# A change to a kernel

A Trainium2 kernel in Tile for eight cores. Each change is traced through the code before it is run; then its result is given, and at the end why.

## The inputs

From the reference program:

~~~python
D_MODEL = 1024
BATCH = 1
SEQ = 512
DEPTH = 2
DEC_BATCH = 1
DEC_SEQ = 256
PAST_LEN = 128
ATT_HEADS = 4
ATT_QK_DIM = 64
ATT_V_DIM = 128
ATT_WIDTH = ATT_HEADS * ATT_V_DIM
LSTM_HEADS = 4
LSTM_QK_DIM = 64
LSTM_V_DIM = 128
LSTM_WIDTH = LSTM_HEADS * LSTM_V_DIM
MIX_WIDTH = ATT_WIDTH + LSTM_WIDTH
N_GATES = 4 * LSTM_HEADS
COL_WIDTHS = (ATT_HEADS * 2 * ATT_QK_DIM,
              ATT_HEADS * 2 * ATT_QK_DIM,
              ATT_WIDTH,
              LSTM_HEADS * LSTM_QK_DIM,
              LSTM_HEADS * LSTM_QK_DIM,
              LSTM_WIDTH,
              LSTM_WIDTH,
              N_GATES)
IN_WIDTH = 512 + 512 + 512 + 256 + 256 + 512 + 512 + 16
V_COLS = ((1024, 1536), (2048, 2560))
D_FF = 2816
CONV_WIDTH = 3
Q_BLOCK = 128
CHUNK = 128
ALPHA = (2 * DEPTH) ** 0.25
BETA = (8 * DEPTH) ** -0.25
EPS = 1e-5
kernel_name = "hybrid_diffattn_mlstm_encoder"
_drawn_inputs = setup_float32
def setup_float32(seed: int = 0) -> dict:
    key = jax.random.key(0)
    ks = jax.random.split(key, 20)
    f32 = jnp.float32
    nrm = lambda k, shape: jax.random.normal(k, shape, f32)
    col = jnp.arange(IN_WIDTH)
    v_mask = ((col >= V_COLS[0][0]) & (col < V_COLS[0][1])) | ((col >= V_COLS[1][0]) & (col < V_COLS[1][1]))
    col_scale = jnp.where(v_mask, BETA, 1.0).astype(f32)
    w_in = nrm(ks[2], (DEPTH, D_MODEL, IN_WIDTH)) * (D_MODEL ** -0.5) * col_scale
    f_off = jnp.linspace(3.0, 6.0, LSTM_HEADS, dtype=f32)
    zero_h = jnp.zeros((LSTM_HEADS,), f32)
    gate_off = jnp.concatenate([zero_h, f_off, zero_h, f_off])
    gate_bias = gate_off + 0.1 * nrm(ks[3], (DEPTH, N_GATES))
    return {
        "x_prompt": nrm(ks[0], (BATCH, SEQ, D_MODEL)),
        "x_sample": nrm(ks[1], (DEC_BATCH, DEC_SEQ, D_MODEL)),
        "w_in": w_in,
        "gate_bias": gate_bias,
        "lam_q1": 0.1 * nrm(ks[4], (DEPTH, ATT_QK_DIM)),
        "lam_k1": 0.1 * nrm(ks[5], (DEPTH, ATT_QK_DIM)),
        "lam_q2": 0.1 * nrm(ks[6], (DEPTH, ATT_QK_DIM)),
        "lam_k2": 0.1 * nrm(ks[7], (DEPTH, ATT_QK_DIM)),
        "att_norm_g": 1.0 + 0.02 * nrm(ks[8], (DEPTH, ATT_WIDTH)),
        "lstm_norm_g": 1.0 + 0.02 * nrm(ks[9], (DEPTH, LSTM_WIDTH)),
        "w_out": nrm(ks[10], (DEPTH, MIX_WIDTH, D_MODEL)) * (MIX_WIDTH ** -0.5) * BETA,
        "ln1_g": 1.0 + 0.02 * nrm(ks[11], (DEPTH, D_MODEL)),
        "ln1_b": 0.02 * nrm(ks[12], (DEPTH, D_MODEL)),
        "w_gu": nrm(ks[13], (DEPTH, D_MODEL, 2 * D_FF)) * (D_MODEL ** -0.5) * BETA,
        "conv_w": nrm(ks[14], (DEPTH, CONV_WIDTH, D_FF)) * (CONV_WIDTH ** -0.5),
        "conv_b": 0.02 * nrm(ks[15], (DEPTH, D_FF)),
        "w_down": nrm(ks[16], (DEPTH, D_FF, D_MODEL)) * (D_FF ** -0.5) * BETA,
        "ln2_g": 1.0 + 0.02 * nrm(ks[17], (DEPTH, D_MODEL)),
        "ln2_b": 0.02 * nrm(ks[18], (DEPTH, D_MODEL)),
    }
def setup_float32(seed=0):
    import zlib
    import numpy as np
    out = dict(_drawn_inputs(seed))
    spreads = {}
    factors = {'lam_q1': 4.501,
     'lam_q2': 2.992,
     'lam_k2': 2.793,
     'att_norm_g': 8.0,
     'lstm_norm_g': 8.0,
     'conv_b': 8.0}
    for name, (base, spread) in spreads.items():
        noise = np.random.default_rng([zlib.crc32(name.encode()), seed]).standard_normal(out[name].shape)
        drawn = base * np.exp(spread * noise) if base else spread * noise
        out[name] = __import__('jax').numpy.asarray(drawn.astype(out[name].dtype))
    for name, factor in factors.items():
        out[name] = (out[name] * factor).astype(out[name].dtype)
    return out
def setup_inputs():
    return {k: jnp.asarray(v).astype(jnp.bfloat16) for k, v in setup_float32(0).items()}
~~~

## The kernel

This version passes the check below. Parts that the changes do not touch are left out, as marked.

~~~python
import math
import numpy as np
import concourse.bass as bass
from concourse import mybir
BF = mybir.dt.bfloat16
F32 = mybir.dt.float32
I32 = mybir.dt.int32
ACT = mybir.ActivationFunctionType
OP = mybir.AluOpType
AX = mybir.AxisListType
NCORES = 8
GROUPS = [list(range(NCORES))]
D = 1024
KD = 8
DEPTH = 2
FFC = 352
ALPHA = (2 * DEPTH) ** 0.25
EPS = 1e-5
NEG = -1.0e30
SEQS = {"A": 512, "B": 256}
FBLK = ((0, 128), (128, 128), (256, 96))
TOEP = 896
NSC = 48
# ... lines 24 to 29 left out
def _tables():
# ... lines 31 to 33 left out
    big = np.zeros((NCORES * 128, 2 * TOEP), np.float32)
    small = np.zeros((NCORES * 128, NSC), np.float32)
    blocks = [(0, b) for b in range(4)] + [(1, b) for b in range(2)]
    for pid in range(NCORES):
# ... lines 38 to 42 left out
        small[rows, 0] = j
        small[rows, 1] = 1 - j
# ... lines 45 to 51 left out
    ident = np.eye(128, dtype=np.float32)
    return big, small, ident
def kernel(tc, ins, outs):
    nc = tc.nc
    big_np, small_np, ident_np = _tables()
    big_t = nc.inline_tensor(big_np, name="tab_big")
    small_t = nc.inline_tensor(small_np, name="tab_small")
    ident_t = nc.inline_tensor(ident_np, name="tab_ident")
    pid = nc.sync.partition_id()
    pidg = nc.gpsimd.partition_id()
    hid = nc.sync.snap(pid // 2)
    from contextlib import ExitStack
    with ExitStack() as es:
        cst = es.enter_context(tc.sbuf_pool(name="cst", bufs=1))
# ... lines 66 to 68 left out
        sp = es.enter_context(tc.sbuf_pool(name="sp", bufs=2))
        pp = es.enter_context(tc.psum_pool(name="pp", bufs=3))
        loads = []
        def load(out, in_, eng=None, chain=True):
            ins_ = (eng or nc.sync).dma_start(out=out, in_=in_)
            if chain:
                if len(loads) >= 3:
                    tc.add_manual_dep(
                        ins_.ins,
                        loads[-3].ins.name,
                        mybir.DependencyInfo(mybir.DependencyClass.Sync, mybir.DependencyReason.DATA),
                        reason="pace the loads",
                    )
                loads.append(ins_)
            return ins_
# ... lines 84 to 104 stand in the diff
            lo = wp.tile([128, KD, 512], BF, name="wlo")
            load(lo[:], ins["w_in"][l].rearrange("(k p) f -> p k f", p=128)[:, :, 2560:3072])
            wo = wp.tile([128, KD, D], BF, name="wo", tag="wo")
            src = ins["w_out"][l].rearrange("(k p) f -> p k f", p=128)
            for q in range(4):
                load(wo[:, 2 * q : 2 * q + 2, :], src[:, 2 * q : 2 * q + 2, :])
            gu = wp.tile([128, KD, 2 * FFC], BF, name="wgu")
            src = ins["w_gu"][l].rearrange("(k p) f -> p k f", p=128)
            for q in range(2):
                load(gu[:, 4 * q : 4 * q + 4, 0:FFC], src[:, 4 * q : 4 * q + 4, bass.ds(pid * FFC, FFC)])
                load(gu[:, 4 * q : 4 * q + 4, FFC:], src[:, 4 * q : 4 * q + 4, bass.ds(2816 + pid * FFC, FFC)])
            r.update(wlo=lo, wo=wo, wgu=gu)
            return r
        def load_down(l):
            wdn = wd.tile([128, NCORES, 3, D], BF, name="wdn", tag="wdn")
            for r in range(NCORES):
                rows = ins["w_down"][l][r * FFC : (r + 1) * FFC]
                load(wdn[:, r, 0:2, :], rows[0:256].rearrange("(b p) f -> p b f", p=128))
                load(wdn[0:96, r, 2, :], rows[256:352])
            return dict(wdn=wdn)
# ... lines 125 to 141 stand in the diff
            load(vec[2 * i : 2 * i + 2, :], ins[nm][:, :])
        load(vec[8:10, 0:512], ins["att_norm_g"][:, :])
        load(vec[10:12, 0:512], ins["lstm_norm_g"][:, :])
# ... lines 145 to 169 stand in the diff
        nc.vector.memset(onesb[:], 1.0)
        ones6 = cst.tile([6, 128], F32, name="ones6")
# ... lines 172 to 183 stand in the diff
        nc.vector.memset(convT[:], 0.0)
        nc.vector.tensor_copy(convT[:, 0:2, :], cps[:, 0:2, :])
        nc.vector.tensor_copy(convT[0:96, 2, :], cps[0:96, 2, :])
        ones1 = cst.tile([128, 1], BF, name="ones1")
        nc.vector.memset(ones1[:], 1.0)
        lprod = cst.tile([128, 2, 128], F32, name="lprod")
        nc.vector.tensor_tensor(out=lprod[:], in0=lamv[:, 0:4:2, :], in1=lamv[:, 1:4:2, :], op=OP.mult)
        lsum = cst.tile([128, 2, 2], F32, name="lsum")
        nc.vector.tensor_reduce(
            out=lsum[:], in_=lprod[:].rearrange("p a (l d) -> p a l d", l=2), axis=AX.X, op=OP.add
        )
        lexp = cst.tile([128, 2, 2], F32, name="lexp")
        nc.scalar.activation(lexp[:], lsum[:], ACT.Exp)
        lam = cst.tile([128, 2], F32, name="lam")
        nc.vector.tensor_tensor(out=lam[:], in0=lexp[:, 0, :], in1=lexp[:, 1, :], op=OP.subtract)
        coef = cst.tile([128, 2], F32, name="coef")
        gain = cst.tile([128, 2, 2, 4], F32, name="gain")
        for l in range(DEPTH):
            li = 0.8 - 0.6 * math.exp(-0.3 * l)
            nc.vector.tensor_scalar(
                out=coef[:, l : l + 1], in0=lam[:, l : l + 1], scalar1=li, scalar2=-1.0, op0=OP.add, op1=OP.mult
            )
            nc.vector.scalar_tensor_tensor(
                out=coef[:, l : l + 1], in0=coef[:, l : l + 1], scalar=dsc, in1=dinv, op0=OP.mult, op1=OP.add
            )
# ... lines 209 to 215 stand in the diff
            for q in range(2):
                nc.vector.tensor_tensor(
                    out=gtmp[:], in0=gbias[:, l * 16 : l * 16 + 16], in1=small[:, 2 + 16 * q : 18 + 16 * q], op=OP.mult
                )
                nc.vector.tensor_reduce(out=gb[:, l, q : q + 1], in_=gtmp[:], axis=AX.X, op=OP.add)
        evy = {}
        xf = {}
        xb = {}
        for s in ("A", "B"):
# ... lines 225 to 231 stand in the diff
                nc.vector.tensor_copy(evy[s][:, 0:half, b * 128 : b * 128 + 128], tps[:, 0:half, :])
                nc.scalar.copy(evy[s][:, half:, b * 128 : b * 128 + 128], tps[:, half:, :])
# ... lines 234 to 240 stand in the diff
                nc.vector.tensor_copy(xf[s][:], ops[:])
                xb[s] = sp.tile([128, KD, tl], BF, name=f"xb{s}")
                nc.vector.tensor_copy(xb[s][:], xf[s][:])
        def gate_weights(l):
            w = wt[l]
            for q in range(2):
                t = sp.tile([128, KD, 16], F32, name="gwt", bufs=1)
                nc.vector.tensor_tensor(
                    out=t[:],
                    in0=w["wg"][:],
                    in1=small[:, 2 + 16 * q : 18 + 16 * q].unsqueeze(1).to_broadcast([128, KD, 16]),
                    op=OP.mult,
                )
                r = sp.tile([128, KD], F32, name="gwr", bufs=1)
# ... lines 255 to 347 stand in the diff
            tl = n // NCORES
            st = state[s]
            pT = sp.tile([128, nb, n], BF, name=f"pT{s}", tag=f"pT{s}", bufs=2)
            for qb in range(nb):
                ps = pp.tile([128, 512], F32, name="sc", tag="sc", bufs=2)
                nc.tensor.matmul(ps[:, 0:n], st["qT"][0:64, qb * 128 : qb * 128 + 128], st["kT"][0:64, :], start=True, stop=True)
                nt = sp.tile([128, 512], F32, name="a_nt", tag="tf", bufs=6)
                mx = sp.tile([128, 1], F32, name="a_mx")
                o = 384 - 128 * qb
                nc.vector.tensor_tensor_reduce(
                    out=nt[:, 0:n], in0=ps[:, 0:n], in1=alibi[:, o : o + n], scale=-1.0, scalar=1.0e30,
                    op0=OP.add, op1=OP.min, accum_out=mx[:],
                )
                p = sp.tile([128, 512], BF, name="a_p", bufs=2)
                sm = sp.tile([128, 1], F32, name="a_sm")
                nc.scalar.activation(p[:, 0:n], nt[:, 0:n], ACT.Exp, scale=-1.0, bias=mx[:], accum_out=sm[:])
                rc = sp.tile([128, 1], F32, name="a_rc")
                nc.vector.reciprocal(rc[:], sm[:])
# ... lines 366 to 372 stand in the diff
                eng(pT[:, :, qb * 128 : qb * 128 + 128], tp[:, 0:nb, :])
            ops = pp.tile([128, 512], F32, name="mm")
            for kb in range(nb):
                nc.tensor.matmul(ops[:, 0:n], st["v"][:, kb, 0:128], pT[:, kb, :], start=kb == 0, stop=kb == nb - 1)
            nc.scalar.copy(send[:, :, 0, :], ops[:, 0:n].rearrange("p (r t) -> p r t", t=tl))
        def mlstm(l, s, send):
# ... lines 379 to 390 stand in the diff
            for sb in range(nb):
                ps = pp.tile([128, 512], F32, name="sc", tag="sc", bufs=2)
                nc.tensor.matmul(
                    ps[:, 0:n], st["kT"][64:128, sb * 128 : sb * 128 + 128], st["qT"][64:128, :], start=True, stop=True
                )
                t = sp.tile([128, 512], F32, name="m_t", tag="tf", bufs=6)
# ... lines 397 to 405 stand in the diff
                    nc.tensor.matmul(
                        den[:, jb : jb + 1], sq[:, sb, jb * 128 : jb * 128 + 128], ones1[:], start=sb == 0, stop=sb == nb - 1
                    )
            for jb in range(nb):
                for sb in range(nb):
                    nc.tensor.matmul(
                        num[:, jb, :], sq[:, sb, jb * 128 : jb * 128 + 128], st["v"][:, sb, 128:256], start=sb == 0, stop=sb == nb - 1
# ... lines 413 to 425 stand in the diff
        def alltoall(dst, src):
            with tc.collective(replica_groups=GROUPS, shared_outs=[dst], sems=1) as cc:
                (recv,) = cc.sems
                inc = cc.remote_dma_broadcast_einops(dst, src, remote_sem=recv, rearrange="R p S f -> S p R f")
# ... lines 430 to 435 left out
        def mix_send(l, s):
            tl = SEQS[s] // NCORES
            send = sp.tile([128, NCORES, 2, tl], BF, name=f"msend{s}", bufs=1)
            attention(l, s, send)
            mlstm(l, s, send)
            got = sp.tile([128, NCORES, 2, tl], BF, name=f"mgot{s}", bufs=1)
            alltoall(got[:].rearrange("p r a t -> p r (a t)"), send[:].rearrange("p r a t -> p r (a t)"))
            state[s]["got"] = got
        def ogate(l, s):
            tl = SEQS[s] // NCORES
            ps = pp.tile([128, 4, tl], F32, name="ogp", tag="mm")
            for h in range(4):
                for k in range(KD):
                    nc.tensor.matmul(
                        ps[:, h, :], wt[l]["wlo"][:, k, h * 128 : h * 128 + 128], xb[s][:, k, :], start=k == 0, stop=k == KD - 1
# ... lines 451 to 511 stand in the diff
            tl = SEQS[s] // NCORES
            ev = sp.tile([128, KD, SEQS[s]], BF, name=f"evy{s}", bufs=1)
            allgather(ev[:], xb[s][:], "R p k t -> S p k (R t)")
            evy[s] = ev
        def out_proj(l, s):
            tl = SEQS[s] // NCORES
            got = state[s]["got"]
            gv = got[:].rearrange("p (h j) a t -> p h j (a t)", j=2)
            x = sp.tile([128, 4, 2 * tl], F32, name=f"hx{s}", tag=f"w2{s}", bufs=3)
            nc.vector.tensor_tensor(out=x[:], in0=gv[:, :, 0, :], in1=gv[:, :, 1, :], op=OP.add)
# ... lines 522 to 540 stand in the diff
                in0=x[:].rearrange("p h (a t) -> p h a t", a=2),
                in1=r[:, 0 : 8 * tl].rearrange("p (h a t) -> p h a t", h=4, a=2),
                op=OP.mult,
            )
            yp = pp.tile([128, KD, tl], F32, name="yp", tag="mm")
            mv = mx[:].rearrange("p a h t -> p (a h) t")
            for dk in range(KD):
                for k in range(KD):
# ... lines 549 to 557 stand in the diff
            tl = n // NCORES
            ev = evy[s]
            w = wt[l]["wgu"]
            send = sp.tile([128, NCORES, 3, tl], BF, name=f"fsend{s}", bufs=1)
            nc.gpsimd.memset(send[96:128, :, 2, :], 0.0)
            for i, (o, m) in enumerate(FBLK):
                gp = pp.tile([128, 512], F32, name="mm")
                for k in range(KD):
                    nc.tensor.matmul(gp[0:m, 0:n], w[:, k, o : o + m], ev[:, k, :], start=k == 0, stop=k == KD - 1)
                c = sp.tile([128, 512], F32, name="f_c", tag="tf", bufs=6)
                nc.scalar.activation(
                    c[0:m, 0:n], gp[0:m, 0:n], ACT.Identity,
                    scale=convT[0:m, i, 3 * l + 1 : 3 * l + 2], bias=convT[0:m, i, 6 + l : 7 + l],
                )
                nc.vector.scalar_tensor_tensor(
                    out=c[0:m, 1:n], in0=gp[0:m, 0 : n - 1], scalar=convT[0:m, i, 3 * l : 3 * l + 1], in1=c[0:m, 1:n],
                    op0=OP.mult, op1=OP.add,
# ... lines 575 to 581 left out
                upp = pp.tile([128, 512], F32, name="mm")
# ... lines 583 to 586 left out
                nc.vector.tensor_tensor(
# ... lines 588 to 590 left out
                    op=OP.mult,
                )
            got = sp.tile([128, NCORES, 3, tl], BF, name=f"fgot{s}", bufs=1)
            alltoall(got[:].rearrange("p r a t -> p r (a t)"), send[:].rearrange("p r a t -> p r (a t)"))
            state[s]["fgot"] = got
        def ffn_down(l, s):
            tl = SEQS[s] // NCORES
            got = state[s]["fgot"]
            w = wt[l]["wdn"]
            yp = pp.tile([128, KD, tl], F32, name="yp", tag="mm")
            for dk in range(KD):
                i = 0
                for r in range(NCORES):
                    for b, (o, m) in enumerate(FBLK):
                        nc.tensor.matmul(
                            yp[:, dk, :], w[0:m, r, b, dk * 128 : dk * 128 + 128], got[0:m, r, b, :],
# ... lines 607 to 618 stand in the diff
            nc.vector.tensor_copy(o[:], op[0:tl].rearrange("t k d -> t (k d)"))
            pool, tag = (wp, "wo") if s == "A" else (wd, "wdn")
            al = pool.tile([tl, NCORES, D], BF, name=f"fall{s}", tag=tag)
            allgather(al[:], o[:])
# ... lines 623 to 645 stand in the diff
                else:
                    finish(s)
~~~

## The check

Each version is built for the chip and then run in the instruction-level simulator with its race detector on. The run must end, and the outputs must be finite and agree with the reference within bounds. A version can fail by a data race, a semaphore race, a deadlock, NaN or inf, wrong values, a read of memory that it has not written, or a refusal by the build. The simulator fills memory that was never written with NaN and refuses most reads of bytes that still belong to an earlier tile. Tile gives a tile its slot at its first write; tiles of one tag take their slots in the order in which the code first writes them, while other ready work may be reordered; a deadlock over slots is found when the kernel is built.

## Change 1, to the kernel above

~~~diff
--- before.py
+++ after.py
@@ -84,21 +84,21 @@
         xin = {"A": ins["x_prompt"][0], "B": ins["x_sample"][0]}
         xnat = {}
         ident = cst.tile([128, 128], F32, name="ident")
-        load(ident[:], ident_t[:, :])
+        load(ident[:], ident_t[:, :], chain=False)
         wt = {}
-        def load_in(l):
+        def load_in(l, chain=True):
             w = ins["w_in"][l].rearrange("(k p) f -> p k f", p=128)
             wq = wp.tile([128, KD, 128], BF, name="wq")
             wk = wp.tile([128, KD, 128], BF, name="wk")
             wv = wp.tile([128, KD, 258], BF, name="wv")
             wg = wp.tile([128, KD, 16], BF, name="wg")
-            load(wk[:, :, 0:64], w[:, :, bass.ds(512 + pid * 64, 64)])
-            load(wk[:, :, 64:128], w[:, :, bass.ds(1792 + hid * 64, 64)])
-            load(wq[:, :, 0:64], w[:, :, bass.ds(pid * 64, 64)])
-            load(wq[:, :, 64:128], w[:, :, bass.ds(1536 + hid * 64, 64)])
-            load(wv[:, :, 0:128], w[:, :, bass.ds(1024 + hid * 128, 128)])
-            load(wv[:, :, 128:256], w[:, :, bass.ds(2048 + hid * 128, 128)])
-            load(wg[:], w[:, :, 3072:3088])
+            load(wg[:], w[:, :, 3072:3088], chain=chain)
+            load(wv[:, :, 128:256], w[:, :, bass.ds(2048 + hid * 128, 128)], chain=chain)
+            load(wv[:, :, 0:128], w[:, :, bass.ds(1024 + hid * 128, 128)], chain=chain)
+            load(wk[:, :, 0:64], w[:, :, bass.ds(512 + pid * 64, 64)], chain=chain)
+            load(wk[:, :, 64:128], w[:, :, bass.ds(1792 + hid * 64, 64)], chain=chain)
+            load(wq[:, :, 0:64], w[:, :, bass.ds(pid * 64, 64)], chain=chain)
+            load(wq[:, :, 64:128], w[:, :, bass.ds(1536 + hid * 64, 64)], chain=chain)
             return dict(wq=wq, wk=wk, wv=wv, wg=wg)
         def load_mid(l):
             r = {}
@@ -125,17 +125,26 @@
         xall = wd.tile([128, 6, D], BF, name="xall", tag="wdn")
         for s in ("B", "A"):
             xnat[s] = xall[:, 0:4] if s == "A" else xall[:, 4:6]
-        load(xnat["A"][:, 0:2], xin["A"][0:256].rearrange("(b p) d -> p b d", p=128))
-        wt[0] = load_in(0)
-        load(xnat["A"][:, 2:4], xin["A"][256:512].rearrange("(b p) d -> p b d", p=128))
-        load(xnat["B"], xin["B"].rearrange("(b p) d -> p b d", p=128))
+        for b in range(4):
+            load(xall[:, b], xin["A"][b * 128 : b * 128 + 128], eng=nc.scalar, chain=False)
+        small = cst.tile([128, NSC], F32, name="small")
+        load(small[:], small_t[bass.ds(pid * 128, 128), :], chain=False)
+        gbias = cst.tile([128, 32], BF, name="gbias")
+        load(gbias[:], ins["gate_bias"].rearrange("l d -> (l d)").partition_broadcast(128), eng=nc.scalar, chain=False)
+        wt[0] = load_in(0, chain=False)
+        load(xnat["B"], xin["B"].rearrange("(b p) d -> p b d", p=128), eng=nc.scalar, chain=False)
+        lamv = cst.tile([128, 4, 128], BF, name="lamv")
+        for i, nm in enumerate(("lam_q1", "lam_k1", "lam_q2", "lam_k2")):
+            load(lamv[:, i, :], ins[nm].rearrange("l d -> (l d)").partition_broadcast(128), eng=nc.scalar, chain=False)
         xown = {}
         for s in ("A", "B"):
             tl = SEQS[s] // NCORES
             xown[s] = xp.tile([tl, D], BF, name=f"xown{s}")
             load(xown[s][:], xin[s][bass.ds(pid * tl, tl), :])
-        small = cst.tile([128, NSC], F32, name="small")
-        load(small[:], small_t[bass.ds(pid * 128, 128), :])
+        big = cst.tile([128, 2 * TOEP], F32, name="big")
+        load(big[:], big_t[bass.ds(pid * 128, 128), :])
+        alibi = big[:, 0:TOEP]
+        cmask = big[:, TOEP:]
         vec = cst.tile([12, D], BF, name="vec")
         nc.gpsimd.memset(vec[:], 0.0)
         for i, nm in enumerate(("ln1_g", "ln1_b", "ln2_g", "ln2_b")):
@@ -145,25 +154,16 @@
         cvec = cst.tile([8, FFC], BF, name="cvec")
         load(cvec[0:6, :], ins["conv_w"].rearrange("l j f -> (l j) f"))
         load(cvec[6:8, :], ins["conv_b"][:, :])
-        lamv = cst.tile([128, 4, 128], BF, name="lamv")
-        for i, nm in enumerate(("lam_q1", "lam_k1", "lam_q2", "lam_k2")):
-            load(lamv[:, i, :], ins[nm].rearrange("l d -> (l d)").partition_broadcast(128))
-        gbias = cst.tile([128, 32], BF, name="gbias")
-        load(gbias[:], ins["gate_bias"].rearrange("l d -> (l d)").partition_broadcast(128))
-        big = cst.tile([128, 2 * TOEP], F32, name="big")
-        load(big[:], big_t[bass.ds(pid * 128, 128), :])
-        alibi = big[:, 0:TOEP]
-        cmask = big[:, TOEP:]
         wt[0].update(load_mid(0))
         wt[0].update(load_down(0))
-        wt[1] = load_in(1)
-        wt[1].update(load_mid(1))
         identb = cst.tile([128, 128], BF, name="identb")
         nc.vector.tensor_copy(identb[:], ident[:])
-        ones_f = cst.tile([128, 128], F32, name="ones_f")
-        nc.vector.memset(ones_f[:], 1.0)
         onesb_mean = cst.tile([128, 128], BF, name="onesb_mean")
         nc.vector.memset(onesb_mean[:], 1.0 / D)
+        onesb_am = cst.tile([128, 128], BF, name="onesb_am")
+        nc.vector.memset(onesb_am[:], ALPHA / D)
+        epst = cst.tile([128, 1], F32, name="epst")
+        nc.vector.memset(epst[:], EPS)
         onesb_hd = cst.tile([128, 128], BF, name="onesb_hd")
         nc.vector.memset(onesb_hd[:], 1.0 / 128)
         onesb = cst.tile([128, 128], BF, name="onesb")
@@ -172,12 +172,12 @@
         nc.vector.memset(ones6[:], 1.0)
         dsc = small[:, 0:1]
         dinv = small[:, 1:2]
-        vps = pp.tile([128, KD, 12], BF, name="mm", tag="tp", bufs=2)
+        vps = pp.tile([128, KD, 12], BF, name="mm", tag="tp", bufs=1)
         for k in range(KD):
             nc.tensor.transpose(vps[:, k, :], vec[0:12, k * 128 : (k + 1) * 128], identb[0:12, 0:12])
         vecT = cst.tile([128, KD, 12], F32, name="vecT")
         nc.vector.tensor_copy(vecT[:], vps[:])
-        cps = pp.tile([128, 3, 8], BF, name="cps", tag="tp", bufs=2)
+        cps = pp.tile([128, 3, 8], BF, name="cps", tag="tp", bufs=1)
         for i, (o, n) in enumerate(FBLK):
             nc.tensor.transpose(cps[0:n, i, :], cvec[0:8, o : o + n], identb[0:8, 0:8])
         convT = cst.tile([128, 3, 8], F32, name="convT")
@@ -209,7 +209,9 @@
             nc.vector.tensor_scalar(
                 out=gain[:, l, 0, :], in0=vecT[:, 0:4, 8 + l], scalar1=1.0 - li, scalar2=None, op0=OP.mult
             )
-            nc.vector.tensor_copy(gain[:, l, 1, :], vecT[:, 0:4, 10 + l])
+            nc.vector.tensor_scalar(
+                out=gain[:, l, 1, :], in0=vecT[:, 0:4, 10 + l], scalar1=0.5, scalar2=None, op0=OP.mult
+            )
         gb = cst.tile([128, 2, 2], F32, name="gb")
         gtmp = cst.tile([128, 16], F32, name="gtmp")
         for l in range(DEPTH):
@@ -225,7 +227,7 @@
             tl = SEQS[s] // NCORES
             evy[s] = sp.tile([128, KD, SEQS[s]], BF, name=f"evy{s}", bufs=1)
             for b in range(SEQS[s] // 128):
-                tps = pp.tile([128, KD, 128], BF, name="tps", tag="tp", bufs=2)
+                tps = pp.tile([128, KD, 128], BF, name="tps", tag="mm")
                 for k in range(KD):
                     nc.tensor.transpose(tps[:, k, :], xnat[s][:, b, k * 128 : (k + 1) * 128], identb[:])
                 half = KD // 2
@@ -234,7 +236,7 @@
         def own_x():
             for s in ("A", "B"):
                 tl = SEQS[s] // NCORES
-                ops = pp.tile([128, KD, tl], BF, name="ops", tag="tp", bufs=2)
+                ops = pp.tile([128, KD, tl], BF, name="ops", tag="tp", bufs=1)
                 for k in range(KD):
                     nc.tensor.transpose(ops[:, k, :], xown[s][:, k * 128 : (k + 1) * 128], identb[0:tl, 0:tl])
                 xf[s] = sp.tile([128, KD, tl], F32, name=f"xf{s}")
@@ -255,93 +257,95 @@
                 nc.vector.tensor_reduce(out=r[:], in_=t[:], axis=AX.X, op=OP.add)
                 nc.vector.tensor_copy(w["wv"][:, :, 256 + q], r[:])
         state = {}
-        def in_proj(l, s):
+        def in_v(l, s):
+            nb = SEQS[s] // 128
+            w = wt[l]
+            ev = evy[s]
+            G = sp.tile([128, 2, nb], F32, name=f"G{s}", bufs=1)
+            v = sp.tile([128, nb, 256], BF, name=f"v{s}", bufs=1)
+            for b in range(nb):
+                ps = pp.tile([128, 512], F32, name=f"pv{s}", tag="mm")
+                for k in range(KD):
+                    nc.tensor.matmul(
+                        ps[:, 0:258], ev[:, k, b * 128 : b * 128 + 128], w["wv"][:, k, :], start=k == 0, stop=k == KD - 1
+                    )
+                nc.scalar.copy(v[:, b, :], ps[:, 0:256])
+                nc.vector.tensor_tensor(out=G[:, :, b], in0=ps[:, 256:258], in1=gb[:, l, :], op=OP.add)
+            state[s] = dict(v=v, G=G)
+        def in_qk(l, s):
             n = SEQS[s]
-            nb = n // 128
-            tl = n // NCORES
             w = wt[l]
             ev = evy[s]
             kT = sp.tile([128, n], BF, name=f"kT{s}", bufs=1)
             qT = sp.tile([128, n], BF, name=f"qT{s}", bufs=1)
             for dst, nm in ((kT, "wk"), (qT, "wq")):
-                ps = pp.tile([128, 512], F32, name="mm")
+                ps = pp.tile([128, 512], F32, name=f"p{nm}{s}", tag="mm")
                 for k in range(KD):
                     nc.tensor.matmul(ps[:, 0:n], w[nm][:, k, :], ev[:, k, :], start=k == 0, stop=k == KD - 1)
                 if nm == "wk":
                     nc.vector.tensor_copy(dst[:], ps[:, 0:n])
                 else:
                     nc.scalar.mul(dst[:], ps[:, 0:n], 0.125)
-            v = sp.tile([128, nb, 256], BF, name=f"v{s}", bufs=1)
-            for b in range(nb):
-                ps = pp.tile([128, 512], F32, name="mm")
-                for k in range(KD):
-                    nc.tensor.matmul(
-                        ps[:, 0:258], ev[:, k, b * 128 : b * 128 + 128], w["wv"][:, k, :], start=k == 0, stop=k == KD - 1
-                    )
-                nc.scalar.copy(v[:, b, 0:256], ps[:, 0:256])
-                gi = b + (0 if s == "A" else 4)
-                nc.vector.tensor_tensor(out=state["G"][:, :, gi], in0=ps[:, 256:258], in1=gb[:, l, :], op=OP.add)
-            state[s] = dict(kT=kT, qT=qT, v=v)
-        def gates(l):
-            G = state["G"]
-            ab = sp.tile([128, 6], F32, name="g_ab", bufs=1)
+            state[s].update(kT=kT, qT=qT)
+        def gates(s):
+            n = SEQS[s] // 128
+            G = state[s]["G"]
+            ab = sp.tile([128, n], F32, name=f"g_ab{s}", bufs=1)
             nc.scalar.activation(ab[:], G[:, 1, :], ACT.Abs)
-            ex = sp.tile([128, 6], F32, name="g_ex", bufs=1)
+            ex = sp.tile([128, n], F32, name=f"g_ex{s}", bufs=1)
             nc.scalar.activation(ex[:], ab[:], ACT.Exp, scale=-1.0)
-            ln = sp.tile([128, 6], F32, name="g_ln", bufs=1)
+            ln = sp.tile([128, n], F32, name=f"g_ln{s}", bufs=1)
             nc.scalar.activation(ln[:], ex[:], ACT.Ln, bias=1.0)
-            lf = sp.tile([128, 6], F32, name="g_lf", bufs=1)
+            lf = sp.tile([128, n], F32, name=f"g_lf{s}", bufs=1)
             nc.vector.scalar_tensor_tensor(out=lf[:], in0=G[:, 1, :], scalar=0.0, in1=ln[:], op0=OP.min, op1=OP.subtract)
-            tp = pp.tile([6, 2, 128], F32, name="g_tp", tag="sm", bufs=1)
+            tp = pp.tile([n, 2, 128], F32, name=f"g_tp{s}", tag="sm", bufs=2)
             nc.tensor.matmul(tp[:, 0, :], lf[:], ident[:], start=True, stop=True)
             nc.tensor.matmul(tp[:, 1, :], G[:, 0, :], ident[:], start=True, stop=True)
-            row = sp.tile([6, 2, 128], F32, name="g_row", bufs=1)
+            row = sp.tile([n, 2, 128], F32, name=f"g_row{s}", bufs=1)
             nc.vector.tensor_copy(row[:], tp[:])
             lfr = row[:, 0, :]
             igr = row[:, 1, :]
-            bf_ = sp.tile([6, 128], F32, name="g_bf", bufs=1)
-            nc.vector.tensor_tensor_scan(out=bf_[:], data0=ones6[:], data1=lfr, initial=0.0, op0=OP.mult, op1=OP.add)
+            bf_ = sp.tile([n, 128], F32, name=f"g_bf{s}", bufs=1)
+            nc.vector.tensor_tensor_scan(out=bf_[:], data0=ones6[0:n, :], data1=lfr, initial=0.0, op0=OP.mult, op1=OP.add)
             tot = bf_[:, 127:128]
-            pre = pp.tile([6, 2], F32, name="g_pre", tag="sm", bufs=1)
-            nc.tensor.matmul(pre[:, 0:1], small[0:6, 34:40], tot, start=True, stop=True)
-            t1 = sp.tile([6, 128], F32, name="g_t1", bufs=1)
+            pre = pp.tile([n, 2], F32, name=f"g_pre{s}", tag="sm", bufs=2)
+            nc.tensor.matmul(pre[:, 0:1], small[0:n, 34 : 34 + n], tot, start=True, stop=True)
+            t1 = sp.tile([n, 128], F32, name=f"g_t1{s}", bufs=1)
             nc.vector.scalar_tensor_tensor(out=t1[:], in0=bf_[:], scalar=-2.0, in1=lfr, op0=OP.mult, op1=OP.add)
-            nc.vector.tensor_scalar(out=t1[:], in0=t1[:], scalar1=tot, scalar2=small[0:6, 0:1], op0=OP.add, op1=OP.mult)
-            B = sp.tile([6, 128], F32, name="g_B", bufs=1)
+            nc.vector.tensor_scalar(out=t1[:], in0=t1[:], scalar1=tot, scalar2=small[0:n, 0:1], op0=OP.add, op1=OP.mult)
+            B = sp.tile([n, 128], F32, name=f"g_B{s}", bufs=1)
             nc.vector.scalar_tensor_tensor(out=B[:], in0=bf_[:], scalar=pre[:, 0:1], in1=t1[:], op0=OP.add, op1=OP.add)
-            u = sp.tile([6, 128], F32, name="g_u", bufs=1)
+            u = sp.tile([n, 128], F32, name=f"g_u{s}", bufs=1)
             nc.vector.tensor_tensor(out=u[:], in0=igr, in1=B[:], op=OP.subtract)
-            cf = sp.tile([6, 128], F32, name="g_cf", bufs=1)
+            cf = sp.tile([n, 128], F32, name=f"g_cf{s}", bufs=1)
             nc.vector.tensor_tensor_scan(out=cf[:], data0=u[:], data1=u[:], initial=NEG, op0=OP.max, op1=OP.max)
-            cb = sp.tile([6, 128], F32, name="g_cb", bufs=1)
+            cb = sp.tile([n, 128], F32, name=f"g_cb{s}", bufs=1)
             nc.vector.tensor_tensor_scan(
                 out=cb[:, ::-1], data0=u[:, ::-1], data1=u[:, ::-1], initial=NEG, op0=OP.max, op1=OP.max
             )
-            dg = sp.tile([6, 6], F32, name="g_dg", bufs=1)
-            nc.vector.tensor_scalar(out=dg[:], in0=ident[0:6, 0:6], scalar1=cf[:, 127:128], scalar2=None, op0=OP.mult)
-            bm = pp.tile([6, 6], F32, name="g_bm", tag="sm", bufs=1)
-            nc.tensor.matmul(bm[:], ones6[:, 0:6], dg[:], start=True, stop=True)
-            bmm = sp.tile([6, 6], F32, name="g_bmm", bufs=1)
-            nc.vector.tensor_tensor(out=bmm[:], in0=bm[:], in1=small[0:6, 40:46], op=OP.add)
-            cpre = sp.tile([6, 1], F32, name="g_cpre", bufs=1)
+            dg = sp.tile([n, n], F32, name=f"g_dg{s}", bufs=1)
+            nc.vector.tensor_scalar(out=dg[:], in0=ident[0:n, 0:n], scalar1=cf[:, 127:128], scalar2=None, op0=OP.mult)
+            bm = pp.tile([n, n], F32, name=f"g_bm{s}", tag="sm", bufs=2)
+            nc.tensor.matmul(bm[:], ones6[0:n, 0:n], dg[:], start=True, stop=True)
+            bmm = sp.tile([n, n], F32, name=f"g_bmm{s}", bufs=1)
+            nc.vector.tensor_tensor(out=bmm[:], in0=bm[:], in1=small[0:n, 40 : 40 + n], op=OP.add)
+            cpre = sp.tile([n, 1], F32, name=f"g_cpre{s}", bufs=1)
             nc.vector.tensor_reduce(out=cpre[:], in_=bmm[:], axis=AX.X, op=OP.max)
-            df = sp.tile([6, 128], F32, name="g_df", bufs=1)
+            df = sp.tile([n, 128], F32, name=f"g_df{s}", bufs=1)
             nc.vector.tensor_tensor(out=df[:], in0=cb[:], in1=cf[:], op=OP.subtract)
-            nc.vector.scalar_tensor_tensor(out=df[:], in0=df[:], scalar=small[0:6, 0:1], in1=cf[:], op0=OP.mult, op1=OP.add)
+            nc.vector.scalar_tensor_tensor(out=df[:], in0=df[:], scalar=small[0:n, 0:1], in1=cf[:], op0=OP.mult, op1=OP.add)
             nc.vector.tensor_scalar(out=df[:], in0=df[:], scalar1=cpre[:], scalar2=-1.0, op0=OP.max, op1=OP.mult)
-            rr = sp.tile([6, 2, 128], F32, name="g_rr", bufs=1)
+            rr = sp.tile([n, 2, 128], F32, name=f"g_rr{s}", bufs=1)
             nc.vector.tensor_tensor(out=rr[:, 0, :], in0=df[:], in1=B[:], op=OP.min)
             nc.vector.tensor_tensor(out=rr[:, 1, :], in0=rr[:, 0, :], in1=B[:], op=OP.subtract)
-            up = pp.tile([128, 2, 6], F32, name="g_up", tag="sm", bufs=1)
-            nc.tensor.matmul(up[:, 0, :], u[:], ident[0:6, 0:6], start=True, stop=True)
-            nc.tensor.matmul(up[:, 1, :], rr[:, 1, :], ident[0:6, 0:6], start=True, stop=True)
-            ucol = sp.tile([128, 6], F32, name="g_ucol", bufs=1)
+            up = pp.tile([128, 2, n], F32, name=f"g_up{s}", tag="sm", bufs=2)
+            nc.tensor.matmul(up[:, 0, :], u[:], ident[0:n, 0:n], start=True, stop=True)
+            nc.tensor.matmul(up[:, 1, :], rr[:, 1, :], ident[0:n, 0:n], start=True, stop=True)
+            ucol = sp.tile([128, n], F32, name=f"g_ucol{s}", bufs=1)
             nc.vector.tensor_copy(ucol[:], up[:, 0, :])
-            ecol = sp.tile([128, 6], F32, name="g_ecol", bufs=1)
+            ecol = sp.tile([128, n], F32, name=f"g_ecol{s}", bufs=1)
             nc.scalar.activation(ecol[:], up[:, 1, :], ACT.Exp)
-            state["ucol"] = ucol
-            state["ecol"] = ecol
-            state["rr"] = rr
+            state[s].update(ucol=ucol, ecol=ecol, rr=rr)
         def attention(l, s, send):
             n = SEQS[s]
             nb = n // 128
@@ -366,7 +370,7 @@
                 nc.vector.tensor_scalar(
                     out=p[:, 0:n], in0=p[:, 0:n], scalar1=rc[:], scalar2=coef[:, l : l + 1], op0=OP.mult, op1=OP.mult
                 )
-                tp = pp.tile([128, 4, 128], BF, name="a_tp", tag="tp", bufs=2)
+                tp = pp.tile([128, 4, 128], BF, name="a_tp", tag="tp", bufs=1)
                 for kb in range(nb):
                     nc.tensor.transpose(tp[:, kb, :], p[:, kb * 128 : kb * 128 + 128], identb[:])
                 eng = nc.scalar.copy if qb % 2 == 0 else nc.vector.tensor_copy
@@ -379,12 +383,11 @@
             n = SEQS[s]
             nb = n // 128
             tl = n // NCORES
-            b0 = 0 if s == "A" else 4
             st = state[s]
-            rr = state["rr"]
+            rr = st["rr"]
             rb = pp.tile([128, 512], F32, name="sc", tag="sc", bufs=2)
             for b in range(nb):
-                nc.tensor.matmul(rb[:, b * 128 : b * 128 + 128], ident[0:6, b0 + b : b0 + b + 1].to_broadcast([6, 128]), rr[:, 0, :], start=True, stop=True)
+                nc.tensor.matmul(rb[:, b * 128 : b * 128 + 128], ident[0:nb, b : b + 1].to_broadcast([nb, 128]), rr[:, 0, :], start=True, stop=True)
             rbs = sp.tile([128, 512], F32, name="m_rbs", tag="tf", bufs=6)
             nc.scalar.copy(rbs[:, 0:n], rb[:, 0:n])
             sq = sp.tile([128, nb, n], BF, name=f"sq{s}", tag=f"pT{s}", bufs=2)
@@ -397,9 +400,9 @@
                 o = 384 - 128 * sb
                 nc.gpsimd.tensor_tensor(out=t[:, 0:n], in0=rbs[:, 0:n], in1=cmask[:, o : o + n], op=OP.add)
                 pe = sp.tile([128, 512], F32, name="m_pe", tag="tf", bufs=6)
-                nc.scalar.activation(pe[:, 0:n], t[:, 0:n], ACT.Exp, bias=state["ucol"][:, b0 + sb : b0 + sb + 1])
+                nc.scalar.activation(pe[:, 0:n], t[:, 0:n], ACT.Exp, bias=st["ucol"][:, sb : sb + 1])
                 nc.vector.tensor_tensor(out=sq[:, sb, :], in0=ps[:, 0:n], in1=pe[:, 0:n], op=OP.mult)
-            den = pp.tile([128, 4], F32, name="den", tag="sm", bufs=1)
+            den = pp.tile([128, 4], F32, name="den", tag="sm", bufs=2)
             num = pp.tile([128, 4, 128], F32, name="num", tag="mm")
             for jb in range(nb):
                 for sb in range(nb):
@@ -413,13 +416,13 @@
                     )
             dd = sp.tile([128, 4], F32, name="m_dd")
             nc.scalar.activation(dd[:, 0:nb], den[:, 0:nb], ACT.Abs)
-            nc.vector.tensor_tensor(out=dd[:, 0:nb], in0=dd[:, 0:nb], in1=state["ecol"][:, b0 : b0 + nb], op=OP.max)
+            nc.vector.tensor_tensor(out=dd[:, 0:nb], in0=dd[:, 0:nb], in1=st["ecol"][:, 0:nb], op=OP.max)
             nc.vector.reciprocal(dd[:, 0:nb], dd[:, 0:nb])
             hn = sp.tile([128, 4, 128], BF, name="m_hn")
             nc.vector.tensor_tensor(
                 out=hn[:, 0:nb, :], in0=num[:, 0:nb, :], in1=dd[:, 0:nb].unsqueeze(2).to_broadcast([128, nb, 128]), op=OP.mult
             )
-            tp = pp.tile([128, 4, 128], BF, name="m_tp", tag="tp", bufs=2)
+            tp = pp.tile([128, 4, 128], BF, name="m_tp", tag="tp", bufs=1)
             for jb in range(nb):
                 nc.tensor.transpose(tp[:, jb, :], hn[:, jb, :], identb[:])
             nc.scalar.copy(send[:, :, 1, :], tp[:, 0:nb, :].rearrange("p b (r t) -> p (b r) t", t=tl))
@@ -451,61 +454,47 @@
                     )
             th = sp.tile([128, 4, tl], F32, name=f"th{s}", tag=f"w2{s}", bufs=3)
             nc.scalar.activation(th[:], ps[:], ACT.Tanh, scale=0.5)
-            gg = sp.tile([128, 4, 2, tl], F32, name=f"gg{s}", tag=f"w2{s}", bufs=3)
-            for h in range(4):
-                nc.vector.tensor_scalar(
-                    out=gg[:, h, 1, :], in0=th[:, h, :], scalar1=1.0, scalar2=0.5, op0=OP.add, op1=OP.mult
-                )
-                nc.vector.tensor_scalar(
-                    out=gg[:, h, 1, :], in0=gg[:, h, 1, :], scalar1=gain[:, l, 1, h : h + 1], scalar2=None, op0=OP.mult
-                )
-            nc.vector.tensor_copy(gg[:, :, 0, :], gain[:, l, 0, :].unsqueeze(2).to_broadcast([128, 4, tl]))
+            gg = sp.tile([128, 4, tl], F32, name=f"gg{s}", tag=f"gg{s}", bufs=1)
+            nc.vector.scalar_tensor_tensor(
+                out=gg[:], in0=th[:], scalar=1.0, in1=gain[:, l, 1, :].unsqueeze(2).to_broadcast([128, 4, tl]),
+                op0=OP.add, op1=OP.mult,
+            )
             state[s]["gg"] = gg
         def rstd(ms, n, tag):
             v = sp.tile([128, n], F32, name=f"rs_v{tag}")
-            nc.vector.tensor_scalar(out=v[:], in0=ms, scalar1=EPS, scalar2=None, op0=OP.add)
+            nc.scalar.activation(v[:], ms, ACT.Sqrt, bias=epst[:])
             y = sp.tile([128, n], F32, name=f"rs_y{tag}")
-            yi = y[:].bitcast(I32)
-            nc.vector.tensor_scalar(out=yi, in0=v[:].bitcast(I32), scalar1=1, scalar2=None, op0=OP.arith_shift_right)
-            nc.vector.tensor_scalar(out=yi, in0=yi, scalar1=-1.0, scalar2=float(0x5F3759DF), op0=OP.mult, op1=OP.add)
-            a = sp.tile([128, n], F32, name=f"rs_a{tag}")
-            for _ in range(3):
-                nc.vector.scalar_tensor_tensor(out=a[:], in0=y[:], scalar=-0.5, in1=y[:], op0=OP.mult, op1=OP.mult)
-                nc.vector.tensor_tensor(out=a[:], in0=a[:], in1=v[:], op=OP.mult)
-                nc.vector.scalar_tensor_tensor(out=y[:], in0=a[:], scalar=1.5, in1=y[:], op0=OP.add, op1=OP.mult)
+            nc.vector.reciprocal(y[:], v[:])
             return y
-        def layer_norm(l, which, s, z):
-            tl = SEQS[s] // NCORES
-            n = KD * tl
-            zb = sp.tile([128, KD, tl], BF, name=f"ln_zb{s}", tag=f"w1{s}", bufs=2)
-            nc.scalar.copy(zb[:], z[:])
-            mp = pp.tile([128, 2, 64], F32, name="lnp", tag="sm", bufs=1)
+        def layer_norm(l, which, s, yp):
+            tl = SEQS[s] // NCORES
+            shp = [128, KD, tl]
+            gi = (0 if which == 1 else 4) + l
+            gv = vecT[:, :, gi].unsqueeze(2).to_broadcast(shp)
+            bv = vecT[:, :, gi + 2].unsqueeze(2).to_broadcast(shp)
+            mp = pp.tile([128, 64], F32, name=f"lnp{s}", tag="sm", bufs=2)
             for k in range(KD):
-                nc.tensor.matmul(mp[:, 0, 0:tl], onesb_mean[:], zb[:, k, :], start=k == 0, stop=k == KD - 1)
-            mean = sp.tile([128, 64], F32, name="ln_mean")
-            nc.scalar.copy(mean[:, 0:tl], mp[:, 0, 0:tl])
-            zc = sp.tile([128, KD, tl], F32, name=f"ln_zc{s}", tag=f"w2{s}", bufs=3)
-            nc.vector.tensor_tensor(
-                out=zc[:], in0=z[:], in1=mean[:, 0:tl].unsqueeze(1).to_broadcast([128, KD, tl]), op=OP.subtract
-            )
-            sq = sp.tile([128, KD, tl], BF, name=f"ln_sq{s}", tag=f"w1{s}", bufs=2)
+                nc.tensor.matmul(mp[:, 0:tl], onesb_am[:], xb[s][:, k, :], start=k == 0, stop=False)
+            yb = sp.tile(shp, BF, name=f"ln_yb{s}", tag=f"w1{s}", bufs=2)
+            nc.scalar.copy(yb[:], yp[:])
+            z = sp.tile(shp, F32, name=f"z{s}", tag=f"w2{s}", bufs=3)
+            nc.vector.scalar_tensor_tensor(out=z[:], in0=xf[s][:], scalar=ALPHA, in1=yp[:], op0=OP.mult, op1=OP.add)
+            for k in range(KD):
+                nc.tensor.matmul(mp[:, 0:tl], onesb_mean[:], yb[:, k, :], start=False, stop=k == KD - 1)
+            zc = sp.tile(shp, F32, name=f"ln_zc{s}", tag=f"w2{s}", bufs=3)
+            nc.vector.tensor_tensor(out=zc[:], in0=z[:], in1=mp[:, 0:tl].unsqueeze(1).to_broadcast(shp), op=OP.subtract)
+            sq = sp.tile(shp, BF, name=f"ln_sq{s}", tag=f"w1{s}", bufs=2)
             nc.scalar.activation(sq[:], zc[:], ACT.Square)
-            vp = pp.tile([128, 2, 64], F32, name="lnv", tag="sm", bufs=1)
+            nc.vector.tensor_tensor(out=zc[:], in0=zc[:], in1=gv, op=OP.mult)
+            vp = pp.tile([128, 64], F32, name=f"lnv{s}", tag="sm", bufs=2)
             for k in range(KD):
-                nc.tensor.matmul(vp[:, 0, 0:tl], onesb_mean[:], sq[:, k, :], start=k == 0, stop=k == KD - 1)
-            r = rstd(vp[:, 0, 0:tl], tl, f"n{s}")
-            nc.vector.tensor_tensor(
-                out=zc[:], in0=zc[:], in1=r[:, 0:tl].unsqueeze(1).to_broadcast([128, KD, tl]), op=OP.mult
-            )
-            xo = sp.tile([128, KD, tl], F32, name=f"xf{s}")
-            for k in range(KD):
-                gi = (0 if which == 1 else 4) + l
-                nc.vector.tensor_scalar(
-                    out=xo[:, k, :], in0=zc[:, k, :], scalar1=vecT[:, k, gi : gi + 1], scalar2=vecT[:, k, gi + 2 : gi + 3],
-                    op0=OP.mult, op1=OP.add,
-                )
-            xo_b = sp.tile([128, KD, tl], BF, name=f"xb{s}")
-            nc.scalar.copy(xo_b[:], xo[:])
+                nc.tensor.matmul(vp[:, 0:tl], onesb_mean[:], sq[:, k, :], start=k == 0, stop=k == KD - 1)
+            r = rstd(vp[:, 0:tl], tl, f"n{s}")
+            nc.vector.tensor_tensor(out=zc[:], in0=zc[:], in1=r[:].unsqueeze(1).to_broadcast(shp), op=OP.mult)
+            xo_b = sp.tile(shp, BF, name=f"xb{s}")
+            nc.vector.tensor_tensor(out=xo_b[:], in0=zc[:], in1=bv, op=OP.add)
+            xo = sp.tile(shp, F32, name=f"xf{s}")
+            nc.gpsimd.tensor_tensor(out=xo[:], in0=zc[:], in1=bv, op=OP.add)
             xf[s] = xo
             xb[s] = xo_b
         def gather_x(s):
@@ -522,19 +511,20 @@
             sq = sp.tile([128, 4, 2 * tl], BF, name=f"hsq{s}", tag=f"w1{s}", bufs=2)
             nc.scalar.activation(sq[:], x[:], ACT.Square)
             nq = 8 * tl // 128
-            ms = pp.tile([128, 4], F32, name="ms", tag="sm", bufs=1)
+            ms = pp.tile([128, 4], F32, name="ms", tag="sm", bufs=2)
             sqf = sq[:].rearrange("p h t -> p (h t)")
             for q in range(nq):
                 nc.tensor.matmul(ms[:, q : q + 1], sqf[:, q * 128 : q * 128 + 128], onesb_hd[:, 0:1], start=True, stop=True)
             rc = rstd(ms[:, 0:nq], nq, f"h{s}")
             r = pp.tile([128, 512], F32, name="mm")
             for q in range(nq):
-                dg = sp.tile([128, 128], F32, name="h_dg")
-                nc.vector.tensor_scalar(out=dg[:], in0=ident[:], scalar1=rc[:, q : q + 1], scalar2=None, op0=OP.mult)
-                nc.tensor.matmul(r[:, q * 128 : q * 128 + 128], ones_f[:], dg[:], start=True, stop=True)
+                dg = sp.tile([128, 128], BF, name="h_dg", bufs=4)
+                nc.vector.tensor_scalar(out=dg[:], in0=identb[:], scalar1=rc[:, q : q + 1], scalar2=None, op0=OP.mult)
+                nc.tensor.matmul(r[:, q * 128 : q * 128 + 128], onesb[:], dg[:], start=True, stop=True)
             nc.vector.tensor_tensor(
-                out=x[:], in0=x[:], in1=state[s]["gg"][:].rearrange("p h a t -> p h (a t)"), op=OP.mult
-            )
+                out=x[:, :, 0:tl], in0=x[:, :, 0:tl], in1=gain[:, l, 0, :].unsqueeze(2).to_broadcast([128, 4, tl]), op=OP.mult
+            )
+            nc.vector.tensor_tensor(out=x[:, :, tl:], in0=x[:, :, tl:], in1=state[s]["gg"][:], op=OP.mult)
             mx = sp.tile([128, 2, 4, tl], BF, name=f"mix{s}", tag=f"w1{s}", bufs=2)
             nc.vector.tensor_tensor(
                 out=mx[:].rearrange("p a h t -> p h a t"),
@@ -549,9 +539,7 @@
                     nc.tensor.matmul(
                         yp[:, dk, :], wt[l]["wo"][:, k, dk * 128 : dk * 128 + 128], mv[:, k, :], start=k == 0, stop=k == KD - 1
                     )
-            z = sp.tile([128, KD, tl], F32, name=f"z{s}", tag=f"w2{s}", bufs=3)
-            nc.vector.scalar_tensor_tensor(out=z[:], in0=xf[s][:], scalar=ALPHA, in1=yp[:], op0=OP.mult, op1=OP.add)
-            layer_norm(l, 1, s, z)
+            layer_norm(l, 1, s, yp)
             gather_x(s)
         def ffn_up(l, s):
             n = SEQS[s]
@@ -607,12 +595,10 @@
                             start=i == 0, stop=i == 3 * NCORES - 1,
                         )
                         i += 1
-            z = sp.tile([128, KD, tl], F32, name=f"z{s}", tag=f"w2{s}", bufs=3)
-            nc.vector.scalar_tensor_tensor(out=z[:], in0=xf[s][:], scalar=ALPHA, in1=yp[:], op0=OP.mult, op1=OP.add)
-            layer_norm(l, 2, s, z)
+            layer_norm(l, 2, s, yp)
         def finish(s):
             tl = SEQS[s] // NCORES
-            op = pp.tile([64, KD, 128], BF, name="fop", tag="tp", bufs=2)
+            op = pp.tile([64, KD, 128], BF, name="fop", tag="tp", bufs=1)
             for k in range(KD):
                 nc.tensor.transpose(op[0:tl, k, :], xb[s][:, k, :], identb[:])
             o = sp.tile([tl, D], BF, name=f"fo{s}", tag="a_p", bufs=2)
@@ -623,23 +609,24 @@
             dst = outs[0 if s == "A" else 1][0].rearrange("(r t) d -> t r d", t=tl)
             nc.sync.dma_start(out=dst, in_=al[:])
         for l in range(DEPTH):
-            state["G"] = sp.tile([128, 2, 6], F32, name="G")
+            if l:
+                wt[l] = load_in(l)
+                wt[l].update(load_mid(l))
             gate_weights(l)
-            in_proj(l, "A")
-            in_proj(l, "B")
+            for s in ("A", "B"):
+                in_v(l, s)
+                gates(s)
+                in_qk(l, s)
             if l == 0:
                 own_x()
-            gates(l)
             for s in ("A", "B"):
+                mix_send(l, s)
                 ogate(l, s)
-                mix_send(l, s)
-            if l == 1:
-                wt[1].update(load_down(1))
-            for s in ("A", "B"):
                 out_proj(l, s)
+            if l:
+                wt[l].update(load_down(l))
             for s in ("A", "B"):
                 ffn_up(l, s)
-            for s in ("A", "B"):
                 ffn_down(l, s)
                 if l + 1 < DEPTH:
                     gather_x(s)
~~~

### Trace

1. The hunks in order.
 - The loads of `ident`, `load_in(0)`, `xall`, `small`, `gbias`, `lamv` lose the pacing chain, some going to `nc.scalar`. `big` moves earlier.
 - Layer 1 loads leave the prologue.
 - `ones_f` goes; `onesb_am` and `epst` come.
 - PSUM tag `tp` goes 2→1, `sm` 1→2, and `tps` joins `mm`.
 - `gain[:, l, 1, :]` is halved.
 - `in_proj` splits into `in_v` and `in_qk`; `gates` runs per sequence, with its own tile names for each.
 - `mlstm` indexes per sequence.
 - `gg` gets a tag of its own.
 - `rstd` uses Sqrt and reciprocal.
 - `layer_norm` takes `yp` and builds the mean from `xb` and `yb`.
 - `h_dg` becomes BF with 4 buffers.
 - The layer loop is reordered.

2. PSUM banks. `mm` 3, `sc` 2, `tp` 1, `sm` 2 make 8; before it was 3+2+2+1 = 8. `tps` is 8·128·2 = 2048 bytes, exactly one bank. The Trainium skill gives 8 banks per partition, so the count closes.

3. Does `tp` with one slot deadlock? `vps` is freed by the `vecT` copy, then `cps` by the `convT` copies, then `ops`, one `a_tp` per `qb`, `m_tp` in `mlstm` and, at the end, `fop`. Each is read out before the next is written. In `layer_norm`, `mp` is last read by `zc` and `vp` by `rstd`, two `sm` slots, while `yp` waits in `mm`. No cycle appears.

4. Moved reads. `wt[1]` is set under `if l:` before `gate_weights(l)`. `load_mid(1)` precedes `ogate`, and `load_down(1)` precedes `ffn_down`. `state[s] = dict(v=v, G=G)` comes before `gates(s)` and before `state[s].update(kT=kT, qT=qT)`. `own_x()` precedes the first `ogate`. The scalar-queue loads use no register from `pid`, and the loads that do stay on sync. Every read has its writer.

5. Are the gate tables valid for B? With n=2, `small[0:n, 34 : 34 + n]` takes the top-left 2×2 of the 6×6 table, the part for A's first two blocks. A prefix within a sequence has the same 2×2 form in either direction. The lines that fill columns 34 to 45 are left out. `ident[0:nb, b : b + 1]` selects row b of `rr` with nb rows. `tp`, `bm`, `up` come out [n,128], [n,n], [128,n]; the shapes agree.

6. `layer_norm` numbers. ALPHA/D in BF comes from 1.41421→1.4140625, an error of 1e-4. The group in `mp` opens at k=0 with `xb` and closes at k=7 with `yb`, alone in its bank. `z` has only `yp` in PSUM, and `zc` only `mp`. The GpSimd add reads `zc` and `vecT`, both SBUF. `gg` = (tanh+1)·0.5·g, equal to the old product. BF `h_dg` costs under 0.4 % per token. Nothing illegal here.

7. Pool order. `wo`: layer 0, layer 1, `fallA`. `wdn`: `xall`, layer 0, layer 1, `fallB`. The order is unchanged; the layer 1 first writes now follow layer 0's last readers in the code. `w2` holds `th`, `hx`, `z`, `zc` in turn. Collectives have one order on all cores. No slot cycle is found.

8. SBUF space: do the per-sequence gate tiles fit? The pool definitions for `wp`, `wd`, `xp` are left out, so the least case, one buffer each, is summed. Tiles are padded to 32 bytes.
 - `cst`: `big` 7168, `vec` 2048, `lamv` 1024, `lprod` 1024, `cvec` 704, `ident` 512, `ones6` 512, `vecT` 384, five BF 128-column constants 1280 and small ones 704 = 15360.
 - `wp`: 2048+2048+4128+256+8192+16384+11264 = 44320. `wd`: 8·3·1024·2 = 49152. `xp`: 4096.
 - Subtotal 112928.

9. `sp`, after the change.
 - `evy` 12288; `gwt`, `gwr` 544; `G` 64; `v` 3072; `kT`, `qT` 3072; `xf` 6144; `xb` 3072.
 - `tf` 6·2048 = 12288; `pT` 10240; `a_p` 4096 (sized by `fo`, 1024·2 bytes, two slots).
 - `a_mx`, `a_sm`, `a_rc`, `m_dd` 256; `m_hn` 2048; `msend`, `mgot` 6144; `fsend`, `fgot` 9216.
 - `w2` 9216; `w1` 3072; `gg` 1024+512 = 1536; `rs_*` 1792; `h_dg` 1024.
 - Gates, each sequence: seven [n,128] F32 tiles 3584, `row` 1024, `rr` 1024, nine small tiles 288 = 5920; both 11840.
 - Sum: 101024.

10. Total: 112928 + 101024 = 213952. The Trainium skill's SBUF page gives 224 KiB active less 16 KiB for descriptors, about 208 KiB, which is 212992 bytes. The excess is 960 bytes. Tiles on few partitions do not help, since the allocator reserves their bytes on all 128.

11. Is that consistent with the earlier version passing? Going back removes one gate copy (5920), `gg` (1536), `onesb_am` and `epst` (288), and a difference of 32 in `G`. It restores `ones_f` 512, `rs_a` 896 and `ln_mean` 512. That gives 208096, about 4.8 KiB under the limit. The growth is 5856, more than that margin. Dropping the 32-byte padding saves only about 900 bytes, leaving roughly 50 over. Unseen tiles or a second buffer can only add. The page says "≈", so the exact limit remains uncertain.

12. Weighing. Data flow, slot order, PSUM and arithmetic close on the printed lines. The one finding is the SBUF floor, slightly above the usable size, pushed over by the second set of gate rows and the separate `gg`. It would be met at the build, before any run. The forecast is a refusal for lack of space. The doubt is the approximate limit and how pools reserve their slots; should it fit, the riskiest new access is `small[0:n, 34 : 34 + n]` for B, resting on the table's block form.

Verdict before the run: the build refuses it (chance of passing: 39 in 100).

### Result

The version was refused by the build.

~~~text
ValueError: Not enough space for pool "sp" with 98.65625 kb per partition, max_allocated=0 in MemoryType.SB. There was 97.5625 kb per partition left
Pool allocated at kernel.py:81
~~~

## Trying a fix

Step 10 found it, blaming the second gate set. The message's 98.65625 kb for "sp" is step 9's 101024 bytes; 97.5625 kb is 99904, so 1120 are missing. A repair must free those; sharing `g_row` and `g_bf`, dead before B's gates, frees 1536.

~~~diff
--- before.py
+++ after.py
@@ -302,9 +302,9 @@
             nc.tensor.matmul(tp[:, 0, :], lf[:], ident[:], start=True, stop=True)
             nc.tensor.matmul(tp[:, 1, :], G[:, 0, :], ident[:], start=True, stop=True)
-            row = sp.tile([n, 2, 128], F32, name=f"g_row{s}", bufs=1)
+            row = sp.tile([n, 2, 128], F32, name="g_row", bufs=1)
             nc.vector.tensor_copy(row[:], tp[:])
             lfr = row[:, 0, :]
             igr = row[:, 1, :]
-            bf_ = sp.tile([n, 128], F32, name=f"g_bf{s}", bufs=1)
+            bf_ = sp.tile([n, 128], F32, name="g_bf", bufs=1)
             nc.vector.tensor_tensor_scan(out=bf_[:], data0=ones6[0:n, :], data1=lfr, initial=0.0, op0=OP.mult, op1=OP.add)
             tot = bf_[:, 127:128]
~~~

The pool falls to 99488 bytes, 97.15625 kb, which leaves 416 bytes. The last readers of A's `row` and `bf_` are the lines that make `u` and `B`, ahead of B's gates in the code, so one slot each brings a wait and no cycle. The tables `ucol`, `ecol` and `rr`, read later, stay separate. The remaining risk is a fault that the space error hid, such as the B gate table slice, the numbers of the new `layer_norm` or a slot cycle. Chance of passing: 83 in 100.

The patched version passed the check.

The run confirms that the 1536 freed bytes are enough and that sharing breaks nothing the check sees; the patched version was not run on a chip. The cause's "Step 10 found it, blaming the second gate set" is wrong: the blame is in step 12, which also names the separate `gg`. The patch cures the fault, giving up overlap of the sequences on `g_row` and `g_bf`. `g_t1` and `g_u` could be shared likewise.

## Why change 1 failed

The rule comes from the message: a pool must fit in what the other pools leave per partition. Before the change about 4640 bytes were spare, because one gate set served both sequences and `gg` shared `w2`. The change grew the pools by a net 5760: the gate tiles, `gg`, `onesb_am` and `epst` add more than `ones_f`, `rs_a`, `ln_mean` and the smaller `G` tiles return.

On a chip. The build refuses this version, so no program exists and nothing reaches a chip.

The trace in hindsight. Steps 8 to 10 decided it; step 9's "Sum: 101024" is exact. Step 10's "The excess is 960 bytes" should be 1120: the room left for `sp` was 160 less than the 100064 bytes its figures leave; the difference lies in unprinted lines or the limit. Step 11's "difference of 32 in `G`" has the wrong sign and size: the old `G` took two 64-byte buffers, 128 against 64 now. So "That gives 208096" should be 208192 on its own total, "The growth is 5856" should be 5760, and "about 4.8 KiB" spare was about 4640 bytes by the message. Its "leaving roughly 50 over" rests on the 960 and becomes about 200 with 1120. Step 5's table for B and step 8's single buffers rested on left-out lines. The result settles the room left for `sp` but not the exact limit, and the patched version's pass closes step 5 for the simulator.

To carry over. When a change gives tiles per-sequence names or takes a tile out of a shared tag, add up every pool in padded bytes times buffers, counting tiles on few partitions in full, and compare the sum with what the other pools leave.
